# A change to a kernel

A Trainium2 kernel in raw Bass. Each change is traced through the code before it is run; then its result is given, and at the end why.

## The inputs

From the reference program:

~~~python
D_MODEL = 1024
BATCH = 1
SEQ = 256
DEPTH = 2
N_MIXERS = 2
N_HGRN_LAYERS = (DEPTH + 1) // 2
N_DSA_LAYERS = DEPTH // 2
HGRN_EXPAND = 128
HGRN_HEADS = D_MODEL // HGRN_EXPAND
HGRN_DK = HGRN_EXPAND
HGRN_DV = D_MODEL // HGRN_HEADS
HGRN_CHUNK = 32
ATT_HEADS = 16
ATT_HEAD_DIM = D_MODEL // ATT_HEADS
ATT_KV_HEADS = 2
ATT_GROUP = ATT_HEADS // ATT_KV_HEADS
IDX_HEADS = 8
IDX_HEAD_DIM = 64
TOPK_MAX = 256
Q_BLOCK = 128
DSA_SPLITS = (ATT_HEADS * ATT_HEAD_DIM, ATT_KV_HEADS * ATT_HEAD_DIM, ATT_KV_HEADS * ATT_HEAD_DIM,
              IDX_HEADS * IDX_HEAD_DIM, IDX_HEAD_DIM, IDX_HEADS)
DSA_IN_WIDTH = sum(DSA_SPLITS)
REL_BUCKETS = 32
REL_MAX_DIST = 128
D_FF = 2816
CONV_WIDTH = 3
EPS = 1e-6
NEG_BIG = -1e30
TINY = 1e-30
N_A_LAYERS = DEPTH // 2
N_B_LAYERS = DEPTH - N_A_LAYERS
CHUNK = 128
GMLP_HALF = 2 * D_MODEL
GMLP_GROUPS = 16
GMLP_GROUP_DIM = GMLP_HALF // GMLP_GROUPS
N_HEADS = 8
QK_NOPE = 128
QK_ROPE = 64
V_DIM = 128
KV_RANK = 256
Q_RANK = 512
def setup_inputs(seed=0):
    out = dict(first_inputs(seed))
    for name, value in second_inputs(seed + 1).items():
        if name != "x":
            out[name + "_2"] = value
    return out
def setup_inputs(seed=0):
    import zlib
    import numpy as np
    out = dict(_drawn_inputs(seed))
    spreads = {}
    factors = {'ffn_conv_b': 2.789,
     'ffn_post_g_2': 3.678,
     'mix_pre_g_2': 2.957,
     'gmlp_ln_g_2': 6.76,
     'gmlp_ln_b_2': 6.932,
     'gmlp_b_s_2': 4.459,
     'kv_norm_g_2': 4.174,
     'kv_a_norm_g_2': 4.549,
     'mla_q_norm_g_2': 8.0}
    for name, (base, spread) in spreads.items():
        noise = np.random.default_rng([zlib.crc32(name.encode()), seed]).standard_normal(out[name].shape)
        drawn = base * np.exp(spread * noise) if base else spread * noise
        out[name] = __import__('jax').numpy.asarray(drawn.astype(out[name].dtype))
    for name, factor in factors.items():
        out[name] = (out[name] * factor).astype(out[name].dtype)
    return out
~~~

## The kernel

This version passes the check below. Parts that the changes do not touch are left out, as marked.

~~~python
from contextlib import ExitStack
import numpy as np
import concourse.bass as bass
from concourse import mybir
ALU = mybir.AluOpType
ACT = mybir.ActivationFunctionType
F32 = mybir.dt.float32
F32R = mybir.dt.float32r
I32 = mybir.dt.int32
AX_X = mybir.AxisListType.X
P = 128
L = 256
TB = L // P
D = 1024
KT = D // P
FF = 2816
NF = FF // P
RING = 6
HI_AHEAD = 4
AHEAD = 3
# ... lines 21 to 36 left out
VROW = {}
_at = 0
for _name, _n in VECS:
    VROW[_name] = _at
# ... lines 41 to 76 left out
def two_blocks_kernel(nc, T, out):
# ... lines 78 to 137 left out
    with ExitStack() as ctx:
        def sb(name, shape, dt=F32):
            return ctx.enter_context(nc.sbuf_tensor(name, shape, dt))
# ... lines 141 to 146 left out
        x_hi, x_lo = x_both[:, :, 0, :], x_both[:, :, 1, :]
# ... lines 148 to 152 left out
        H = sb("H", [P, TB, D])
        SQ = sb("SQ", [P, KT, L])
# ... lines 155 to 164 left out
        ss = sb("ss", [P, 2])
        rt = sb("rt", [P, 2])
        warm = sb("warm", [P, 1])
        f_sq = sb("f_sq", [P, 2, 2])
        f_b = sb("f_b", [P, 2])
        f_rt = sb("f_rt", [P, 2])
# ... lines 171 to 176 stand in the diff
        eps6 = sb("eps6", [P, 1])
        eps5 = sb("eps5", [P, 1])
        toe_b = sb("toe_b", [NH_A, BUCKETS])
# ... lines 180 to 183 left out
        ps = ctx.enter_context(nc.psum_tensor("ps", [P, 8, 512], F32))
        toe_dram = nc.dram_tensor("toe_dram", [NH_A, ATT_W], F32).ap()
        def cut(at, *shape):
            n = int(np.prod(shape))
            v = A[:, at:at + n]
            if len(shape) == 2:
                return v.rearrange("p (a b) -> p a b", a=shape[0])
            if len(shape) == 3:
                return v.rearrange("p (a b c) -> p a b c", a=shape[0], b=shape[1])
            return v
        K1 = 1024
        lf, kk, qq, Qd = (cut(2 * n * K1, 8, L) for n in range(4))
        Vh, Gh, Fg = cut(8 * K1, 2, D), cut(10 * K1, 8, L), cut(12 * K1, 8, L)
# ... lines 197 to 241 left out
        vcol = lambda name, j: vec[:, VROW[name] + j:VROW[name] + j + 1]
        sq_flat = SQ[:, :, :].rearrange("p a b -> p (a b)")
        gain_rows = {"mid": cut(10 * K1, D), "p2": cut(11 * K1, D), "gp": cut(12 * K1, D), "p3": cut(10 * K1, D),
# ... lines 245 to 253 left out
        def S(name):
            if name not in sems:
                sems[name] = sem(name)
            return sems[name]
        chain_n = [0]
        a_chain_n = [0]
        def linked(dve, ins):
            chain_n[0] += 1
            ins.then_inc(chain, 1)
            dve.wait_ge(chain, chain_n[0])
# ... lines 264 to 269 left out
        GAINS_IN = {"mid": 32, "p2": 32, "gp": 48, "p3": 80, "p4": 80, "mp": 112, "p5": 112}
        BY_HALF = [(0, 0), (1, 0), (0, 1), (1, 1)]
        BY_ROWS = [(0, 0), (0, 1), (1, 0), (1, 1)]
# ... lines 273 to 282 left out
        def once(what, n, per=1, v=1):
            return S(what), per * TURNS.index(n) + v
        def rows_of(n, v):
            return S("h_rows"), sum(row_parts(m) for m in ROWS[:ROWS.index(n)]) + v
        def row_parts(n):
            return 6 if n in QUARTERS else 4
        def turned(n, v):
            return S("turned"), sum(8 if m in SLICED else 4 for m in TURNS[:TURNS.index(n)]) + v
        def tile(what, f, v):
            return S(what), v + NF * (f - 2 if what == "plain_gs" else f)
        def a_linked(act, ins):
            a_chain_n[0] += 1
            ins.then_inc(a_chain, 1)
            act.wait_ge(a_chain, a_chain_n[0])
# ... lines 297 to 305 left out
        def split_hi(act, c0, n=0):
# ... lines 307 to 312 left out
            nc.scalar.activation(w_hi[:, s, :], raw[:, s, :], ACT.Copy).then_inc(hi_done, 1)
        def split_lo(dve, c0, n=0):
            if c0 >= TOTAL:
                return
            s = c0 % RING
            dve.wait_ge(hi_done, c0 + 1 + RING * n)
            nc.vector.tensor_tensor(w_lo[:, s, :], raw[:, s, :], w_hi[:, s, :].bitcast(F32), ALU.subtract)\
                .then_inc(lo_done, 1)
# ... lines 321 to 326 left out
        def feat_tile(pe, o, c0, m0=0, K=KT, n=0, x_wait=None, xk=0):
# ... lines 328 to 336 left out
        def feat_pair(pe, o, c0, x_wait=None):
# ... lines 338 to 346 left out
        def tok_rows(pe, banks, c0, k, K, blocks=range(TB)):
# ... lines 348 to 355 left out
        def tok_rows_hi_first(pe, banks, c0, k, n):
            s = c0 % RING
            parts = [(ps[:, banks[2 * tb + hf], :], slice(tb * P, tb * P + P), slice(hf * 512, hf * 512 + 512)) for tb, hf in BY_ROWS]
            pe.wait_ge(*x_tiles("x_hi_done", n, k + 1))
# ... lines 360 to 367 left out
        ORDER = {n: BY_HALF if n in ("hgrn", "ffn0") else BY_ROWS for n in ENDS}
        def out_rows(pe, c0, hi, lo, first, last, name, part=(0, 1, 2, 3)):
            s = c0 % RING
            for i in part:
                tb, hf = ORDER[name][i]
# ... lines 373 to 378 left out
        def acc_complete(engine, name, i):
            if i < 3:
                engine.wait_ge(S("acc_bank"), 3 * ENDS.index(name) + i + 1)
            else:
                engine.wait_ge(used, start[name] + size[name])
        def pe_turn(pe, n):
            early = n in NORMED
            if n in SLICED:
                pe.wait_ge(*rows_of(n, 2))
                for k in range(KT):
                    turn_block(pe, n, k, 0)
                for k in range(4):
                    pe.wait_ge(*rows_of(n, 3 + k // 2))
                    turn_block(pe, n, k, 1).then_inc(S("turned"), 1)
                return
            if early:
                pe.wait_ge(*rows_of(n, 2))
                for k in range(KT):
                    turn_block(pe, n, k, 0)
            for q in range(4):
                pe.wait_ge(*rows_of(n, 3 + q if n in QUARTERS else 4 if q > 1 else 2 if n in ("ffn0", "ds") else 3))
# ... lines 400 to 402 left out
                mm.then_inc(S("turned"), 1)
        def turn_block(pe, n, k, tb):
            return pe.transpose(turn_at(n, k)[:, tb * P:tb * P + P], H[:, tb, k * P:k * P + P], c_ident)
        def turn_late(pe, n, k):
            pe.wait_ge(*rows_of(n, 3 + k // 2))
            pe.wait_ge(*x_tiles("x_lo_done", n, k - 3))
            turn_block(pe, n, k, 1).then_inc(S("turned"), 1)
        def turn_at(n, k):
# ... lines 411 to 422 stand in the diff
        def early_square(act, n):
            act.wait_ge(*rows_of(n, 2))
            row_square(act, 0)
        def root_table(act):
            nc.scalar.activation(warm[:, :], eps6[:, :], ACT.Sqrt)
        def act_roots(act, n):
            for tb in range(1 if n in NORMED else 0, TB):
                row_square(act, tb)
            row_root(act, n)
        def row_root(act, n):
            act.wait_ge(*once("row_sq", n, 2, 2))
            nc.scalar.activation(rt[:, :], ss[:, :], ACT.Sqrt, bias=eps6[:, 0:1], scale=1.0 / D).then_inc(S("row_root"), 1)
# ... lines 435 to 445 stand in the diff
            d.then_inc(S("diag_done"), 1)
        R_BANK = {n: {"gm": 0, "kv": 0}.get(n, 7) for n in TURNS}
        KV_BANK = (6, 7, 1)
        def pe_spread(pe, n):
            pe.wait_ge(*once("diag_done", n))
            for tb in range(TB):
                mm = pe.matmul(ps[:, R_BANK[n], tb * P:tb * P + P], ones[:, 0:P], diag[:, tb, :], start=True, stop=True)
            mm.then_inc(S("spread"), 1)
        def dve_spread(dve, n):
            dve.wait_ge(*once("spread", n))
            nc.vector.tensor_copy(R[:, :], ps[:, R_BANK[n], 0:L]).then_inc(S("r_done"), 1)
            dve.wait_ge(*once("r_done", n))
# ... lines 458 to 462 left out
        def act_post(act, n, name, factor=1.0):
            p = POST.index(n)
            for i, (tb, hf) in enumerate(BY_ROWS):
                acc_complete(act, name, i)
                nc.scalar.activation((gs, sl)[hf].rearrange("p a l -> p (a l)"), ps[:, 4 + 2 * tb + hf, :], ACT.Square,
                                     accum_out=f_sq[:, tb, hf:hf + 1]).then_inc(S("f_sq"), 1)
                if hf:
                    act.wait_ge(S("f_sq"), 4 * p + i + 1)
                    act.wait_ge(S("f_b"), 2 * p + tb + 1)
                    nc.scalar.activation(f_rt[:, tb:tb + 1], f_sq[:, tb, 1:2], ACT.Sqrt, bias=f_b[:, tb:tb + 1],
                                         scale=1.0 / (D * factor ** 2)).then_inc(S("f_rt"), 1)
        POST_NEXT = {"p2": "gm", "gp": "ffn3", "p3": "kv", "p4": "ml", "mp": "ffn5", "p5": "out"}
        def row_slices(tb, n):
            w = 256 if tb and n in QUARTERS else 512
            return [slice(a, a + w) for a in range(0, D, w)]
# ... lines 478 to 483 stand in the diff
                        dve.wait_ge(S("in_gain"), GAINS_IN[n])
                    dve.wait_ge(S("f_sq"), 4 * p + 2 * tb + hf + 1)
                    f = slice(hf * 512, hf * 512 + 512)
                    if not hf:
                        nc.vector.tensor_scalar(f_b[:, tb:tb + 1], f_sq[:, tb, 0:1], 1.0 / (D * factor ** 2), 1e-6 / factor ** 2,
                                                ALU.mult, ALU.add).then_inc(S("f_b"), 1)
                    nc.vector.tensor_tensor(sq_flat[:, tb * D + hf * 512:tb * D + hf * 512 + 512], ps[:, 4 + 2 * tb + hf, :], g[:, f],
                                            ALU.mult).then_inc(S("f_gain"), 1)
                dve.wait_ge(S("f_rt"), 2 * p + tb + 1)
                linked(dve, nc.vector.reciprocal(f_r[:, tb:tb + 1], f_rt[:, tb:tb + 1]))
                dve.wait_ge(S("f_gain"), 4 * p + 2 * tb + 2)
                for f in row_slices(tb, POST_NEXT[n]):
                    nc.vector.scalar_tensor_tensor(H[:, tb, f], sq_flat[:, tb * D:tb * D + D][:, f],
                                                   f_r[:, tb:tb + 1], H[:, tb, f], ALU.mult, ALU.add).then_inc(S("h_rows"), 1)
        FN = [f"ffn{f}" for f in range(6)]
# ... lines 499 to 522 left out
        def ffn_pe(pe, f):
            c0 = start[FN[f]]
            n_ = FN[f]
            conv = f < 2
            def up_part(i, n, i0):
                par = i0 % 2
                c = tile_chunk(c0, i0)
                for what, read in enumerate(("gate_read", "up_read")):
                    pe.wait_ge(lo_done, c + what + 1 + RING * n)
                    if f == 4 and i0 == 0:
                        if what == 0:
                            pe.wait_ge(*once("r_done", "kv"))
# ... lines 535 to 544 left out
            def first_tiles():
# ... lines 546 to 548 left out
                for j in range(KT + LAG):
                    if j < KT:
                        pe.wait_ge(*x_tiles("x_hi_done", n_, j + 1))
# ... lines 552 to 554 left out
                    if k >= 0:
                        pe.wait_ge(*x_tiles("x_lo_done", n_, k + 1))
                        if k < 4:
                            turn_late(pe, n_, k + 4)
# ... lines 559 to 563 left out
            def down_part(i, n, i0, c, part=(0, 1, 2, 3)):
                if 0 in part:
                    pe.wait_ge(lo_done, c + 1 + RING * n)
                    pe.wait_ge(*tile("hid_lo", f, i + 1))
                par = i0 % 2
                mm = out_rows(pe, c, h_hi[:, par, :], h_lo[:, par, :], i0 == 0, i0 == NF - 1, n_, part)
                if 3 in part:
                    mm.then_inc(used, 1)
            if f != 4:
                pe_turn(pe, n_)
            if n_ in SLICED:
# ... lines 575 to 583 stand in the diff
            if f != 4:
                pe.wait_ge(*once("r_done", n_))
            else:
                pe.wait_ge(S("kc_v"), 1)
            down_part(0, 0, 0, c0 + 6)
            with pe.Fori(1, 10) as n:
                for i0 in (3, 4):
                    up_part(2 * n + i0 - 2, n - 1, i0)
# ... lines 592 to 600 stand in the diff
                    down_part(21, 0, 21, c0 + 65, (2 * tb, 2 * tb + 1))
        def conv_col(name, f, tile):
            return vec[:, bass.ds(VROW["ffn_conv_w" if name != "b" else "ffn_conv_b"]
                                  + (f * 132 + name * 44 if name != "b" else f * 44) + tile, 1)]
        def ffn_act(act, f):
            c0 = start[FN[f]]
            n_ = FN[f]
            conv = f < 2
            def high(i, par):
                act.wait_ge(*tile("hid", f, i + 1))
                nc.scalar.activation(h_hi[:, par, :], hid[:, par, :], ACT.Copy).then_inc(S("hid_hi"), 1)
            def half(i, n, i0, what, dst, read, done):
# ... lines 613 to 615 left out
                nc.scalar.activation(dst[:, :], ps[:, 2 * (i0 % 2) + what, L:2 * L], ACT.Copy).then_inc(S(done), 1)
            def plain_it(i, n, i0):
                par = i0 % 2
# ... lines 619 to 624 stand in the diff
                if i0 > 0:
                    high(i - 1, 1 - par)
                half(i, n, i0, 1, ua, "up_read", "up_tap")
                if i0 > 1:
                    split_hi(act, c + 2, n)
            def it(i, n, i0):
                if not conv:
# ... lines 632 to 638 left out
                nc.scalar.activation(ga[:, :], gs[:, par, :], ACT.Identity, scale=conv_col(2, f, i),
                                     bias=conv_col("b", f, i)).then_inc(S("gate_tap"), 1)
# ... lines 641 to 644 left out
                split_hi(act, c + 1, n)
                act.wait_ge(*tile("up_read", f, i + 1))
                nc.scalar.activation(ua[:, :], us[:, :], ACT.Identity, scale=conv_col(2, f, NF + i),
# ... lines 648 to 654 stand in the diff
                if f == 4 and i == 0:
                    for j in range(2):
                        act.wait_ge(S("kc_c"), j + 1)
                        nc.scalar.activation(rtmp[:, j, :], cA[:, j, :], ACT.Square).then_inc(S("sq_act"), 1)
# ... lines 659 to 662 left out
            if not conv:
# ... lines 664 to 666 left out
            if conv:
                root_table(act)
            if f == 4:
                for j in range(2):
                    act.wait_ge(S("kc_n"), j + 1)
                    nc.scalar.activation(kc_hi[:, j, :], cA[:, j, :], ACT.Copy, scale=vcol("kv_a_norm_g_2", j)).then_inc(S("kc_hi"), 1)
# ... lines 673 to 678 left out
        def conv_dve(dve, f):
            c0 = start[FN[f]]
            def own(k, i, ins=None):
                if ins is not None:
                    ins.then_inc(S("conv_step"), 1)
                else:
                    dve.wait_ge(S("conv_step"), 3 * i + k + 3 * NF * f)
# ... lines 686 to 691 left out
            def up_second(i):
                own(-1, i)
                own(0, i, tap(us[:, :], ua, 2, NF + i - 1))
# ... lines 695 to 698 left out
            def it(i, n, i0):
# ... lines 700 to 706 left out
                split_lo(dve, c + AHEAD, n)
                if i0 > 0:
                    up_second(i)
                dve.wait_ge(*tile("gate_tap", f, i + 1))
                own(1, i, tap(gs[:, par, :], ga, 1, i))
                if i0 > 0:
# ... lines 713 to 723 stand in the diff
                it(i, 0, i)
            with dve.Fori(1, 10) as n:
                it(2 * n + 1, n - 1, 3)
                it(2 * n + 2, n - 1, 4)
            it(21, 0, 21)
            up_first(NF)
            up_second(NF)
            product(NF, 1)
        def plain_dve(dve, f):
            c0 = start[FN[f]]
            def it(i, n, i0):
# ... lines 735 to 744 stand in the diff
                    split_lo(dve, c + 2 + AHEAD, n)
                dve.wait_ge(*tile("silu", f, i + 1))
                nc.vector.tensor_tensor(ga[:, :], sl[:, par, :], R[:, :], ALU.mult).then_inc(S("plain_step"), 1)
# ... lines 748 to 750 left out
                nc.vector.tensor_tensor(hid[:, par, :], ps[:, 2 * par + 1, 0:L], ua[:, :], ALU.add).then_inc(S("up_read"), 1)
                dve.wait_ge(S("plain_step"), i + 1 + NF * (f - 2))
                dve.wait_ge(*tile("up_read", f, i + 1))
                nc.vector.tensor_tensor(hid[:, par, :], hid[:, par, :], ga[:, :], ALU.mult).then_inc(S("hid"), 1)
            for i in range(3):
                it(i, 0, i)
# ... lines 757 to 762 stand in the diff
            if f == 4:
                dve.wait_ge(S("kc_r"), 1)
                for j in range(2):
# ... lines 766 to 772 stand in the diff
            dve.wait_ge(used, start[FN[f]] + 64)
            low(dve, f, NF, 1)
            if f == 4:
                for j in range(2):
                    dve.wait_ge(S("kc_hi"), j + 1)
                    nc.vector.scalar_tensor_tensor(kc_lo[:, j, :], cA[:, j, :], vcol("kv_a_norm_g_2", j),
                                                   kc_hi[:, j, :].bitcast(F32), ALU.mult, ALU.subtract).then_inc(S("kc_lo"), 1)
            split_lo(dve, start[FN[f]] + (63 if f < 2 else 64) + AHEAD)
        vst = cut(10 * K1, VSTAGES, P)
# ... lines 782 to 792 left out
        def hgrn_pe(pe):
# ... lines 794 to 797 left out
            for tb in range(TB):
                pe.wait_ge(S(f"in_x{tb}"), 16)
                for q in range(4):
# ... lines 801 to 803 left out
                    if tb:
                        mm.then_inc(S("turned"), 1)
# ... lines 806 to 856 left out
            def value_rows(k, tb):
# ... lines 858 to 860 left out
                if tb == 0 and k == 0:
                    pe.wait_ge(S("vec_own"), 1)
                    pe.wait_ge(*once("r_done", "hg"))
# ... lines 864 to 896 left out
            def project(j):
                pe.wait_ge(S("hg_oxlo"), j // 2 + 1)
                pe.wait_ge(lo_done, c0 + 33 + j)
                out_rows(pe, c0 + 32 + j, x_hi[:, j, :], x_lo[:, j, :], j == 0, j == KT - 1, "hgrn").then_inc(used, 1)
# ... lines 901 to 920 left out
        def hgrn_act(act):
# ... lines 922 to 924 left out
            nc.scalar.activation(vec[:, 0:16], ps[:, 0, 0:16], ACT.Copy).then_inc(S("gain0"), 1)
# ... lines 926 to 936 left out
            def sigmoids(g):
# ... lines 938 to 940 left out
                nc.scalar.activation(flat(kk[:, hd, :]), flat(lf[:, hd, :]), ACT.Sigmoid, scale=-1.0).then_inc(S("hg_sig"), 1)
            def bounded(g):
# ... lines 943 to 947 left out
                for j in range(4 * g, 4 * g + 4):
                    nc.scalar.activation(kk[:, j, :], kk[:, j, :], ACT.Copy, scale=lbt[:, 3, j:j + 1]).then_inc(S("hg_k"), 1)
            for t in range(16):
                split_hi(act, c0 + t + HI_AHEAD)
                if t == 1:
                    act.wait_ge(S("vec_ps"), 2)
                    nc.scalar.activation(vec[:, 16:VSTAGES * P], ps[:, 5, 16:VSTAGES * P], ACT.Copy).then_inc(S("vec_own"), 1)
# ... lines 955 to 986 left out
            for b in range(4):
                nc.scalar.activation(Vh[:, b // 2, (b % 2) * 512:(b % 2) * 512 + 512], ps[:, 4 + b, :], ACT.Copy,
                                     scale=r_tok[:, b // 2:b // 2 + 1]).then_inc(S("hg_v"), 1)
# ... lines 990 to 994 left out
            def roots(hg):
                for tb in range(TB):
                    act.wait_ge(S("hg_o"), 2 * hg + tb + 1)
                    for i in range(4):
                        x = nc.scalar.activation(SQ[:, 4 * tb + i, 0:P], ps[:, 4 + 2 * hg + tb, i * P:i * P + P], ACT.Square,
                                                 accum_out=oss[:, 2 * hg + tb, i:i + 1])
                    x.then_inc(S("hg_oss"), 1)
                    act.wait_ge(S("hg_oss"), 2 * hg + tb + 1)
                nc.scalar.activation(oss[:, 2 * hg:2 * hg + 2, :], oss[:, 2 * hg:2 * hg + 2, :], ACT.Sqrt, bias=eps6[:, 0:1],
                                     scale=1.0 / P).then_inc(S("hg_ort"), 1)
# ... lines 1005 to 1164 left out
        def dve_residual(dve, name, h_sem):
            for i, (tb, hf) in enumerate(ORDER[name]):
                acc_complete(dve, name, i)
                f = slice(hf * 512, hf * 512 + 512)
                nc.vector.tensor_tensor(H[:, tb, f], H[:, tb, f], ps[:, 4 + 2 * tb + hf, :], ALU.add).then_inc(h_sem, 1)
# ... lines 1170 to 1214 left out
        def att_act(act, n, NH, per, c_out, between):
            for h in range(NH + 5):
# ... lines 1217 to 1223 left out
                if h < NH:
# ... lines 1225 to 1228 left out
                    nc.scalar.activation(pr[:, h % 4, 0:P], lg[:, h % 2, 0:P], ACT.Exp, bias=s_[:, 0:1], scale=-1.0,
                                         accum_out=s_[:, 2:3]).then_inc(S("at_exp"), 1)
                    nc.scalar.activation(pr[:, h % 4, P:ATT_W], lg[:, h % 2, P:ATT_W], ACT.Exp, bias=s_[:, 1:2], scale=-1.0,
                                         accum_out=s_[:, 3:4]).then_inc(S("at_exp"), 1)
# ... lines 1233 to 1416 left out
        def dsa_act(act):
# ... lines 1418 to 1420 left out
            nc.scalar.activation(ident_r, c_ident, ACT.Copy).then_inc(S("ident_r"), 1)
# ... lines 1422 to 1426 left out
            def read(t, dst):
                act.wait_ge(used, c0 + t + 1)
                nc.scalar.activation(dst, ps[:, DS_BANK(t), 0:L], ACT.Copy).then_inc(S("ds_fa"), 1)
            for t in range(DS_EARLY):
# ... lines 1431 to 1433 left out
                if t == 3:
                    act.wait_ge(S("ds_shift"), 1)
                    nc.scalar.activation(kIu[64:P, :], ps[64:P, 4, 0:L], ACT.Copy).then_inc(S("ds_ku"), 1)
# ... lines 1437 to 1439 left out
                if t == 9:
                    act.wait_ge(S("ds_vps"), 1)
                    act.wait_ge(S("ds_ones"), 1)
                    for tb in range(TB):
                        nc.scalar.activation(vA[:, tb, :, 0:64], ps[:, 4, tb * P:tb * P + P].rearrange("p (g d) -> p g d", g=2),
                                             ACT.Copy, scale=r_tok[:, tb:tb + 1]).then_inc(S("ds_v"), 1)
# ... lines 1446 to 1455 left out
            def turned_probs(j, i):
                act.wait_ge(S("at_tps"), 2 * j + i + 1)
                nc.scalar.activation(pTA[:, i, :], ps[:, 2, 0:ATT_W], ACT.Copy).then_inc(S("at_pt"), 1)
            for i in range(10):
                if 0 <= i - 2 < 8:
                    act.wait_ge(S("da_turn"), i - 1)
                    nc.scalar.activation(x_hi[:, i - 2, :], ps[:, 3, 0:L], ACT.Copy).then_inc(S("at_xhi"), 1)
# ... lines 1463 to 1477 left out
        def dsa_dve(dve):
# ... lines 1479 to 1483 left out
            nc.vector.tensor_scalar(sc, r_tok[:, :], -(64 ** -0.5), None, ALU.mult).then_inc(S("ds_sc"), 1)
# ... lines 1485 to 1487 left out
            def weigh(h):
# ... lines 1489 to 1494 left out
                for tb, w in ((0, slice(0, P)), (1, slice(P, ATT_W))):
                    nc.vector.scalar_tensor_tensor(IS[:, w], r[:, w], wI[:, tb, h:h + 1], (IS if h else c_caus)[:, w],
                                                   ALU.mult, ALU.add).then_inc(S("ds_is" if tb else "ds_is0"), 1)
# ... lines 1498 to 1523 left out
            nc.vector.tensor_tensor(mask_r, maskA, c_caus, ALU.add).then_inc(S("ds_mask"), 1)
# ... lines 1525 to 1542 left out
            def weigh_out(j):
                dve.wait_ge(S("at_ops"), j + 1)
                o = ps[:, 3, 0:4 * 65].rearrange("p (b i c) -> p b i c", b=TB, i=2)
                linked(dve, nc.vector.reciprocal(rc, o[:, :, :, 64]))
# ... lines 1547 to 1554 left out
            for i in range(1, 10):
                if 2 <= i < 8:
                    biased(i)
                if 0 <= i - 2 < 8:
                    dve.wait_ge(S("at_xhi"), i - 1)
                    nc.vector.tensor_tensor(x_lo[:, i - 2, :], ps[:, 3, 0:L], x_hi[:, i - 2, :].bitcast(F32), ALU.subtract)\
                        .then_inc(S("at_xlo"), 1)
                if 2 <= i < 8:
                    bounds(i)
                if i >= 2:
                    split_lo(dve, c0 + 16 + i)
# ... lines 1566 to 1587 stand in the diff
            c0 = start["gmlp"]
            pe_turn(pe, "gm")
            for hf in range(2):
                if hf:
                    pe.wait_ge(S("gm_wst"), 4)
                for k in range(KT):
                    c = c0 + 8 * hf + k
                    pe.wait_ge(lo_done, c + 1)
                    if not hf:
# ... lines 1597 to 1608 left out
            pe.wait_ge(*once("r_done", "gm"))
# ... lines 1610 to 1645 left out
        def gmlp_act(act):
# ... lines 1647 to 1649 left out
            def values(hf):
                act.wait_ge(used, c0 + 8 + 8 * hf)
                for tb in range(TB):
                    for q in range(2):
                        nc.scalar.activation(V2[:, tb, hf * D + q * 512:hf * D + q * 512 + 512], ps[:, V_BANKS[hf][2 * tb + q], :],
                                             ACT.Gelu_apprx_tanh, scale=r_tok[:, tb:tb + 1],
                                             accum_out=lnsum[:, tb, 2 * hf + q:2 * hf + q + 1]).then_inc(S("gm_v"), 1)
# ... lines 1657 to 1662 left out
            act.wait_ge(*once("row_r", "gm"))
# ... lines 1664 to 1668 left out
            def high(g):
                act.wait_ge(S("gm_g"), g + 1)
                nc.scalar.activation(gated(g)[0], hid[:, g % 2, :], ACT.Copy).then_inc(S("gm_ghi"), 1)
# ... lines 1672 to 1697 left out
        def gmlp_dve(dve):
# ... lines 1699 to 1715 left out
            def layer_norm(q, part=range(6)):
# ... lines 1717 to 1719 left out
                for n in part:
# ... lines 1721 to 1726 left out
                    else:
                        dve.wait_ge(S("gm_step"), 4 * q + tb + 3)
                        nc.vector.tensor_tensor(v[tb], v[tb], lnb[:, w], ALU.add).then_inc(S("gm_ln"), 1)
            def front(g):
# ... lines 1731 to 1733 left out
                nc.vector.tensor_tensor(sv[:, :].rearrange("p (b t) -> p b t", b=TB),
                                        ps[:, g % 4, 0:L].rearrange("p (b t) -> p b t", b=TB), b, ALU.add).then_inc(S("gm_sv"), 1)
# ... lines 1736 to 1772 left out
        def dve_rope(dve, n, i, x, bank):
# ... lines 1774 to 1779 left out
            nc.vector.tensor_tensor(x, rtmp[:, 0, :], rtmp[:, 1, :], ALU.add).then_inc(S(f"{n}_rope"), 1)
# ... lines 1781 to 1786 left out
                pe.wait_ge(*x_tiles("x_hi_done", "kv", k + 1))
# ... lines 1788 to 1832 left out
                dve.wait_ge(*x_tiles("x_hi_done", "ffn4", k + 1))
# ... lines 1834 to 1929 left out
        def mla_act(act):
            c0 = start["mla"]
            def value_rows(n):
                act.wait_ge(used, c0 + n + 1)
                for tb in range(TB):
                    nc.scalar.activation(vm[:, tb, n * 512:n * 512 + 512], ps[:, 6 * n + tb, :], ACT.Copy).then_inc(S("kv_v"), 1)
# ... lines 1936 to 1941 left out
            for t in range(4):
                split_hi(act, c0 + 2 + t + HI_AHEAD)
                act.wait_ge(S("mq_c"), t + 1)
                nc.scalar.activation(SQ[:, t, :], cA[:, t, :], ACT.Square).then_inc(S("sq_act"), 1)
            def key(h):
                act.wait_ge(used if h % 4 == 3 else S("kv_part"), c0 + 7 + h // 4 if h % 4 == 3 else 3 * (h // 4) + h % 4 + 1)
                nc.scalar.activation(kn[:, h, :], ps[:, 4 + h % 4, 0:L], ACT.Copy).then_inc(S("kv_kn"), 1)
# ... lines 1949 to 1951 left out
            nc.scalar.activation(RT[:, :], ps[:, 0, 0:L], ACT.Sqrt, bias=eps6[:, 0:1], scale=1.0 / 512).then_inc(S("root_done"), 1)
            key(2)
            key(3)
            for j in range(4):
                act.wait_ge(S("mq_n"), j + 1)
                nc.scalar.activation(x_hi[:, 4 + j, :], cA[:, j, :], ACT.Copy, scale=vcol("mla_q_norm_g_2", j)).then_inc(S("x_hi_done"), 1)
# ... lines 1958 to 1960 left out
            for t in range(4):
# ... lines 1962 to 1964 left out
                nc.scalar.activation(qr[:, t, :], ps[:, t, 0:L], ACT.Copy).then_inc(S("ml_rin"), 1)
                if t == 3:
                    split_hi(act, c0 + 9 + HI_AHEAD)
            def query(h):
# ... lines 1969 to 1971 left out
                nc.scalar.activation(qn[:, h, :], ps[:, QN_BANK[h], 0:L], ACT.Copy).then_inc(S("ml_q"), 1)
# ... lines 1973 to 1981 left out
        def mla_dve(dve):
# ... lines 1983 to 1995 left out
            def query_low(j):
                dve.wait_ge(*x_tiles("x_hi_done", "mq", j + 1))
# ... lines 1998 to 2038 left out
        def _(sp):
# ... lines 2040 to 2044 left out
            for tb in range(TB):
                sp.dma_start(H[:, tb, :], T["x"][0, tb * P:tb * P + P, :]).then_inc(S(f"in_x{tb}"), 16)
# ... lines 2047 to 2055 left out
            for i, (tb, hf) in enumerate(BY_ROWS):
                sp.wait_ge(*rows_of("out", i + 1))
# ... lines 2058 to 2061 left out
        def _(pool):
# ... lines 2063 to 2081 left out
            pool.wait_ge(*rows_of("ffn0", 4))
            pool.wait_ge(S("toe_d"), 16)
            pool.dma_start(toe, bass.AP(tensor=toe_dram.tensor, offset=0, ap=[[1, P], [ATT_W, NH_A], [1, L]]))\
                .then_inc(S("in_toe"), 16)
            nc.gpsimd.memset(A[:, 8 * K1:8 * K1 + 260], 1.0).then_inc(S("ds_ones"), 1)
            def gain(n, src):
                pool.dma_start(gain_rows[n], src.broadcast_to([P, D])).then_inc(S("in_gain"), 16)
# ... lines 2089 to 2095 stand in the diff
            pool.wait_ge(S("gm_wps"), 4)
            pool.dma_start(bsB.rearrange("p a b -> p (a b)"), T["gmlp_b_s_2"].rearrange("a g t -> a (g t)").broadcast_to([P, 2048]))\
                .then_inc(S("in_ln"), 16)
            pool.wait_ge(S("gm_ln"), 8)
            gain("gp", T["mix_post_g_2"][0:1, :])
            pool.wait_ge(*rows_of("ffn3", row_parts("ffn3")))
            gain("p3", T["ffn_post_g_2"][0, 1:2])
            gain("p4", T["ffn_post_g_2"][1, 0:1])
            pool.wait_ge(*rows_of("kv", row_parts("kv")))
            gain("mp", T["mix_post_g_2"][1:2, :])
            pool.wait_ge(S("kc_v"), 1)
            nc.gpsimd.tensor_tensor(R2[:, :], RT[:, :], mhalf[:, 0:1].broadcast_to([P, L]), ALU.pow).then_inc(S("kc_r"), 1)
            pool.wait_ge(*rows_of("ml", row_parts("ml")))
            gain("p5", T["ffn_post_g_2"][1, 1:2])
        @block.scalar
        def _(act):
            hgrn_act(act)
            act_turned(act, "ffn0", lambda j: ("ffn_norm", j), start["ffn0"])
            ffn_act(act, 0)
# ... lines 2115 to 2123 stand in the diff
            gmlp_act(act)
            act_turned(act, "ffn3", lambda j: ("ffn_pre_g_2", 8 + j), start["ffn3"])
            ffn_act(act, 3)
            act_post(act, "p3", "ffn3", 0.5)
            early_square(act, "kv")
# ... lines 2129 to 2131 left out
            early_square(act, "ml")
            mla_act(act)
            act_turned(act, "ffn5", lambda j: ("ffn_pre_g_2", 24 + j), start["ffn5"])
# ... lines 2135 to 2137 left out
        def _(dve):
            hgrn_dve(dve)
            dve_turned(dve, "ffn0", lambda j: ("ffn_norm", j))
            ffn_dve(dve, 0)
            dve_residual(dve, "ffn0", S("h_rows"))
            split_lo(dve, start["dsa"] + 1)
# ... lines 2144 to 2153 stand in the diff
            split_lo(dve, start["gmlp"] + 2)
            gmlp_dve(dve)
            dve_turned(dve, "ffn3", lambda j: ("ffn_pre_g_2", 8 + j))
            ffn_dve(dve, 3)
            dve_post(dve, "p3", "ffn3", 0.5)
            dve_turned(dve, "kv", lambda j: ("kv_norm_g_2", j), range(4))
            split_lo(dve, start["kv"] + 2)
            dve_turned(dve, "kv", lambda j: ("kv_norm_g_2", j), range(4, KT))
# ... lines 2162 to 2165 left out
            dve_turned(dve, "ml", lambda j: ("mix_pre_g_2", 8 + j))
            mla_dve(dve)
            dve_turned(dve, "ffn5", lambda j: ("ffn_pre_g_2", 24 + j))
# ... lines 2169 to 2205 left out
~~~

## The check

Each version is built for the chip and then run in the instruction-level simulator with its race detector on. The run must end, and the outputs must be finite and agree with the reference within bounds. A version can fail by a data race, a semaphore race, a deadlock, NaN or inf, wrong values, a read of memory that it has not written, or a refusal by the build. The simulator fills memory that was never written with NaN and refuses most reads of bytes that still belong to an earlier tile.

## Change 1, to the kernel above

~~~diff
--- before.py
+++ after.py
@@ -171,6 +171,7 @@
         f_r = sb("f_r", [P, 2])
         r_tok = sb("r_tok", [P, 2])
         r2_tok = sb("r2_tok", [P, 2])
+        mgain = sb("mgain", [P, KT])
         vec = sb("vec", [P, VSTAGES * P])
         cst = sb("cst", [P, CCOLS])
         ones = sb("ones", [P, L])
@@ -411,12 +412,14 @@
             if n in SLICED:
                 return ps[:, 2 + k % 4, (k // 4) * L:(k // 4) * L + L]
             return ps[:, 2 + k // 2 if n in NORMED else TURN_BANK[k // 2], (k % 2) * L:(k % 2) * L + L]
+        def gain_col(g):
+            return vcol(*g) if isinstance(g, tuple) else mgain[:, g:g + 1]
         def act_turned(act, n, gain, free):
             if free:
                 act.wait_ge(used, free)
             for k in range(KT):
                 act.wait_ge(*turned(n, k + 1 if n in SLICED else k // 2 + 1))
-                nc.scalar.activation(x_hi[:, k, :], turn_at(n, k), ACT.Copy, scale=vcol(*gain(k))).then_inc(S("x_hi_done"), 1)
+                nc.scalar.activation(x_hi[:, k, :], turn_at(n, k), ACT.Copy, scale=gain_col(gain(k))).then_inc(S("x_hi_done"), 1)
         def row_square(act, tb):
             nc.scalar.activation(sq_flat[:, tb * D:tb * D + D], H[:, tb, :], ACT.Square, accum_out=ss[:, tb:tb + 1])\
                 .then_inc(S("row_sq"), 1)
@@ -435,11 +438,13 @@
         def dve_turned(dve, n, gain, part=range(KT)):
             for k in part:
                 dve.wait_ge(*x_tiles("x_hi_done", n, k + 1 if n in SLICED else 2 * (k // 2) + 2))
-                nc.vector.scalar_tensor_tensor(x_lo[:, k, :], turn_at(n, k), vcol(*gain(k)), x_hi[:, k, :].bitcast(F32),
+                nc.vector.scalar_tensor_tensor(x_lo[:, k, :], turn_at(n, k), gain_col(gain(k)), x_hi[:, k, :].bitcast(F32),
                                                ALU.mult, ALU.subtract).then_inc(S("x_lo_done"), 1)
         def dve_roots(dve, n):
             dve.wait_ge(*once("row_root", n))
             nc.vector.reciprocal(r_tok[:, :], rt[:, :]).then_inc(S("row_r"), 1)
+            dve_diag(dve, n)
+        def dve_diag(dve, n):
             dve.wait_ge(*once("row_r", n))
             for tb in range(TB):
                 d = nc.vector.tensor_scalar(diag[:, tb, :], c_ident, r_tok[:, tb:tb + 1], None, ALU.mult)
@@ -478,6 +483,8 @@
         def dve_post(dve, n, name, factor=1.0):
             p = POST.index(n)
             g = gain_rows[n]
+            if n == "p2":
+                dve.wait_ge(S("mid_dve"), 4)
             for tb in range(TB):
                 for hf in range(2):
                     if not hf and not tb:
@@ -575,9 +582,11 @@
                 first_tiles()
             else:
                 up_part(0, 0, 0)
-            if f != 4:
+            if f not in (2, 4):
                 pe_spread(pe, n_)
             up_part(1, 0, 1)
+            if f == 2:
+                pe_spread(pe, n_)
             if f == 4:
                 pe_sum(pe, "kc", ps[:, 7, 0:L], 2, rtmp)
             up_part(2, 0, 2)
@@ -592,9 +601,14 @@
                     down_part(2 * n + i0 - 4, n - 1, i0 - 2, tile_chunk(c0, i0) + 2)
             up_part(21, 0, 21)
             down_part(19, 0, 19, c0 + 63)
-            if conv:
+            if f == 0:
                 down_part(20, 0, 20, c0 + 64)
                 down_part(21, 0, 21, c0 + 65)
+            elif f == 1:
+                down_part(20, 0, 20, c0 + 64, (0, 1, 2))
+                down_part(21, 0, 21, c0 + 65, (0, 1))
+                down_part(20, 0, 20, c0 + 64, (3,))
+                down_part(21, 0, 21, c0 + 65, (2, 3))
             else:
                 for tb in range(TB):
                     down_part(20, 0, 20, c0 + 64, (2 * tb, 2 * tb + 1))
@@ -619,6 +633,8 @@
                 c = tile_chunk(c0, i0) + HI_AHEAD
                 split_hi(act, c, n)
                 half(i, n, i0, 0, us, "gate_read", "gate_tap")
+                if f == 2 and i0 == 0:
+                    mid_second_root(act)
                 split_hi(act, c + 1, n)
                 act.wait_ge(*tile("plain_gs", f, i + 1))
                 nc.scalar.activation(sl[:, par, :], gs[:, par, :], ACT.Silu).then_inc(S("silu"), 1)
@@ -648,7 +664,9 @@
                                      bias=conv_col("b", f, NF + i)).then_inc(S("up_tap"), 1)
                 if i0 > 1:
                     split_hi(act, c + 2, n)
-            if f != 4:
+            if f == 2:
+                mid_roots_act(act)
+            elif f != 4:
                 act_roots(act, n_)
             for i in range(3):
                 it(i, 0, i)
@@ -713,11 +731,14 @@
                     product(i, 1 - par)
                 own(1, i)
                 tap(gs[:, par, :], ga, 2, i).then_inc(S("conv_gs"), 1)
-                split_lo(dve, c + 1 + AHEAD, n)
+                if i0 < NF - 1:
+                    split_lo(dve, c + 1 + AHEAD, n)
                 if i0 > 0:
                     low(dve, f, i, 1 - par)
                 dve.wait_ge(used, gate_at + 1)
                 nc.vector.tensor_tensor(us[:, :], ps[:, 2 * par + 1, 0:L], R[:, :], ALU.mult).then_inc(S("up_read"), 1)
+                if i0 == NF - 1:
+                    split_lo(dve, c + 1 + AHEAD, n)
                 if 1 < i0 < NF - 1:
                     split_lo(dve, c + 2 + AHEAD, n)
             for i in range(3):
@@ -735,10 +756,14 @@
                 par = i0 % 2
                 c = tile_chunk(c0, i0)
                 gate_at = c + 1 + RING * n
-                split_lo(dve, c + AHEAD, n)
+                if f != 2 or i0:
+                    split_lo(dve, c + AHEAD, n)
                 dve.wait_ge(*tile("gate_tap", f, i + 1))
                 nc.vector.tensor_tensor(gs[:, par, :], ps[:, 2 * par, 0:L], us[:, :], ALU.add).then_inc(S("gate_read"), 1)
                 split_lo(dve, c + 1 + AHEAD, n)
+                if f == 2 and i0 == 0:
+                    mid_roots_dve(dve)
+                    dve_spread(dve, "ffn2")
                 dve.wait_ge(*tile("gate_read", f, i + 1))
                 nc.vector.tensor_tensor(gs[:, par, :], gs[:, par, :], R[:, :], ALU.mult).then_inc(S("plain_gs"), 1)
                 if i0 > 1:
@@ -757,6 +782,8 @@
                 if f == 4 and i == 1:
                     dve.wait_ge(S("sum_done"), 1)
                     nc.vector.tensor_scalar(RT[:, :], ps[:, 7, 0:L], 1.0 / 256, 1e-6, ALU.mult, ALU.add).then_inc(S("kc_v"), 1)
+                if f == 2 and i == 2:
+                    mid_rows(dve)
             with dve.Fori(1, 10) as n:
                 it(2 * n + 1, n - 1, 3)
                 it(2 * n + 2, n - 1, 4)
@@ -766,7 +793,7 @@
                     nc.vector.tensor_tensor(cA[:, j, :], cA[:, j, :], R2[:, :], ALU.mult).then_inc(S("kc_n"), 1)
             it(21, 0, 21)
         def ffn_dve(dve, f):
-            if f != 4:
+            if f not in (2, 4):
                 dve_roots(dve, FN[f])
                 dve_spread(dve, FN[f])
             (conv_dve if f < 2 else plain_dve)(dve, f)
@@ -1566,22 +1593,50 @@
                 if 0 <= i - 1 < 8:
                     weigh_out(i - 1)
             dve_residual(dve, "dsa", S("h_rows"))
-        def mid_act(act):
+        mid_junk = cut(0, 4, D)
+        def mid_square(act, tb):
+            nc.scalar.activation(mid_junk[:, 2 * tb, :], H[:, tb, :], ACT.Square, accum_out=ss[:, tb:tb + 1]).then_inc(S("row_sq"), 1)
+            act.wait_ge(S("mid_hg"), tb + 1)
+            nc.scalar.activation(mid_junk[:, 2 * tb + 1, :], sq_flat[:, tb * D:tb * D + D], ACT.Square, accum_out=f_sq[:, tb, 0:1])\
+                .then_inc(S("mid_act"), 1)
+        def mid_first(act):
+            act.wait_ge(*rows_of("ffn2", 2))
+            mid_square(act, 0)
+        def mid_roots_act(act):
+            mid_square(act, 1)
+            row_root(act, "ffn2")
+        def mid_second_root(act):
+            act.wait_ge(S("mid_dve"), 2)
+            nc.scalar.activation(f_rt[:, :], f_b[:, :], ACT.Sqrt, bias=eps6[:, 0:1], scale=1.0 / D).then_inc(S("mid_act"), 1)
+        def mid_product(pool, tb):
+            pool.wait_ge(*rows_of("ffn2", 6 if tb else 2))
+            nc.gpsimd.tensor_tensor(sq_flat[:, tb * D:tb * D + D], H[:, tb, :], gain_rows["mid"], ALU.mult).then_inc(S("mid_hg"), 1)
+        def mid_residual(dve):
+            fn, fp = VROW["final_norm"], VROW["ffn_pre_g_2"]
+            nc.vector.tensor_tensor(mgain[:, :], vec[:, fn:fn + KT], vec[:, fp:fp + KT], ALU.mult).then_inc(S("mid_dve"), 1)
+            for i, (tb, hf) in enumerate(BY_ROWS):
+                acc_complete(dve, "ffn1", i)
+                w = 256 if tb else 512
+                for a in range(0, 512, w):
+                    f = slice(hf * 512 + a, hf * 512 + a + w)
+                    nc.vector.tensor_tensor(H[:, tb, f], H[:, tb, f], ps[:, 4 + 2 * tb + hf, a:a + w], ALU.add).then_inc(S("h_rows"), 1)
+                if i == 1:
+                    split_lo(dve, start["ffn2"] + 1)
+        def mid_roots_dve(dve):
+            dve.wait_ge(*once("row_root", "ffn2"))
+            linked(dve, nc.vector.reciprocal(f_r[:, :], rt[:, :]))
+            linked(dve, nc.vector.tensor_tensor(f_b[:, :], f_r[:, :], f_r[:, :], ALU.mult))
+            dve.wait_ge(S("mid_act"), 2)
+            nc.vector.tensor_tensor(f_b[:, :], f_b[:, :], f_sq[:, :, 0], ALU.mult).then_inc(S("mid_dve"), 1)
+            dve.wait_ge(S("mid_act"), 3)
+            linked(dve, nc.vector.reciprocal(r2_tok[:, :], f_rt[:, :]))
+            nc.vector.tensor_tensor(r_tok[:, :], r2_tok[:, :], f_r[:, :], ALU.mult).then_inc(S("row_r"), 1)
+            dve_diag(dve, "ffn2")
+        def mid_rows(dve):
+            dve.wait_ge(*turned("ffn2", 8))
             for tb in range(TB):
-                act.wait_ge(S("h4"), 2 * tb + 2)
-                a_linked(act, nc.scalar.activation(sq_flat[:, tb * D:tb * D + D], H[:, tb, :], ACT.Square, accum_out=ss[:, tb:tb + 1]))
-                nc.scalar.activation(rt[:, tb:tb + 1], ss[:, tb:tb + 1], ACT.Sqrt, bias=eps6[:, 0:1], scale=1.0 / D)\
-                    .then_inc(S("mid_root"), 1)
-        def mid_dve(dve):
-            dve_residual(dve, "ffn1", S("h4"))
-            dve.wait_ge(S("h4"), 4)
-            dve.wait_ge(S("in_gain"), GAINS_IN["mid"])
-            for tb in range(TB):
-                dve.wait_ge(S("mid_root"), tb + 1)
-                linked(dve, nc.vector.reciprocal(f_r[:, tb:tb + 1], rt[:, tb:tb + 1]))
-                for f in row_slices(tb, "ffn2"):
-                    nc.vector.scalar_tensor_tensor(H[:, tb, f], H[:, tb, f], f_r[:, tb:tb + 1], gain_rows["mid"][:, f],
-                                                   ALU.mult, ALU.mult).then_inc(S("h_rows"), 1)
+                nc.vector.tensor_scalar(H[:, tb, :], sq_flat[:, tb * D:tb * D + D], f_r[:, tb:tb + 1], None, ALU.mult)\
+                    .then_inc(S("mid_dve"), 1)
         def gated(g):
             return (h_hi[:, g, :], h_lo[:, g, :]) if g < 2 else (x_hi[:, g % KT, :], x_lo[:, g % KT, :])
         def gmlp_pe(pe):
@@ -2089,7 +2144,9 @@
             pool.wait_ge(*rows_of("ffn1", 4))
             gain("mid", T["final_norm"].rearrange("(a d) -> a d", a=1))
             gain("p2", T["ffn_post_g_2"][0, 0:1])
-            pool.wait_ge(*rows_of("ffn2", row_parts("ffn2")))
+            pool.wait_ge(S("in_gain"), GAINS_IN["mid"])
+            for tb in range(TB):
+                mid_product(pool, tb)
             pool.dma_start(WS, T["gmlp_w_s_2"][0].rearrange("g t c -> t g c")).then_inc(S("in_ws"), 16)
             pool.dma_start(lng, T["gmlp_ln_g_2"].broadcast_to([P, 2048])).then_inc(S("in_ln"), 16)
             pool.dma_start(lnb, T["gmlp_ln_b_2"].broadcast_to([P, 2048])).then_inc(S("in_ln"), 16)
@@ -2115,9 +2172,9 @@
             dsa_act(act)
             act_turned(act, "ffn1", lambda j: ("ffn_norm", 8 + j), start["ffn1"])
             ffn_act(act, 1)
-            mid_act(act)
-            early_square(act, "ffn2")
-            act_turned(act, "ffn2", lambda j: ("ffn_pre_g_2", j), start["ffn2"])
+            mid_first(act)
+            act.wait_ge(S("mid_dve"), 1)
+            act_turned(act, "ffn2", lambda j: j, start["ffn2"])
             ffn_act(act, 2)
             act_post(act, "p2", "ffn2", 0.5)
             early_square(act, "gm")
@@ -2144,10 +2201,11 @@
             dsa_dve(dve)
             dve_turned(dve, "ffn1", lambda j: ("ffn_norm", 8 + j))
             ffn_dve(dve, 1)
-            mid_dve(dve)
-            split_lo(dve, start["ffn2"] + 1)
-            dve_turned(dve, "ffn2", lambda j: ("ffn_pre_g_2", j))
+            mid_residual(dve)
+            dve_turned(dve, "ffn2", lambda j: j, range(4))
             split_lo(dve, start["ffn2"] + 2)
+            dve_turned(dve, "ffn2", lambda j: j, range(4, KT))
+            split_lo(dve, start["ffn2"] + 3)
             ffn_dve(dve, 2)
             dve_post(dve, "p2", "ffn2", 0.5)
             dve_turned(dve, "gm", lambda j: ("mix_pre_g_2", j))
~~~

### Trace

1. Hunks in order.
- `mgain` [P, 8] is added: 32 bytes per partition.
- `gain_col` lets `act_turned` and `dve_turned` take a column of `vec` or `mgain`.
- `dve_diag` is split out of `dve_roots`; `dve_post` for "p2" waits `mid_dve` 4.
- PE, f=2: `pe_spread` (bank 7) moves after `up_part(1)`.
- PE, f=1: the last down parts run as 20(0,1,2), 21(0,1), 20(3), 21(2,3).
- ACT, f=2: `mid_roots_act` replaces `act_roots`; `mid_second_root` enters tile 0.
- Conv DVE: at tile 21 one `split_lo` moves after the up read.
- Plain DVE, f=2: the first `split_lo` leaves tile 0; roots and spread enter tile 0; `mid_rows` follows tile 2.
- `mid_act` and `mid_dve` are replaced by helpers over `mid_junk` = A[0:4096], `sq_flat`, `ss`, `f_sq`, `f_b`, `f_rt`, `f_r`, with semaphores `mid_hg`, `mid_act`, `mid_dve`.
- Pool computes `mid_product` before the WS, lng and lnb DMAs; the ACT and DVE call lists follow.

2. Arithmetic. With x the residual, g the final norm and fr = 1/rms(x), h = x·g·fr. `f_b` = fr²·sum((xg)²); `f_rt` = sqrt(`f_b`/D + eps); `r_tok` = `r2_tok`·fr. The transposed raw x is scaled by g·g_pre and later by R from `r_tok`, which is h·r2·g_pre. `mid_rows` stores `sq_flat`·fr = h for the residual. The algebra agrees with the removed form.

3. Counts. `mid_residual` gives 2 increments for tb 0 and 2+2 for tb 1, six in all. `turn_late(7)` waits 3+3 = 6, so the six quarters fit the sliced path. `row_sq` gets one from each `mid_square`, two in all, as `row_root` wants. `mid_act`: 1, 2 from the squares, 3 from the second root. `mid_dve`: 1 mgain, 2 `f_b`, 3 and 4 `mid_rows`. `turned("ffn2", 8)` is right if ffn2 is in SLICED; that list is left out, but the six-part scheme and `first_tiles` with `turn_late` agree with it.

4. Tail of ffn1 on PE. Tile 21 is chunks c0+61 and 62, down 19 is 63, down 20 is 64, down 21 is 65. 20(0,1,2) waits lo 65, and 21(0,1) waits lo 66 and `hid_lo` 22. Part (3,) skips those waits but follows 20(0,…) on the same queue. `used` rises only with part 3, so chunk 64 stays held until its last matmul. Each bank still gets 20 before 21. Does anything need `used` between them? DVE waits `used, start[FN[f]] + 64`, which down 19 meets. No cycle.

5. The moved `split_lo(c+1+AHEAD)` at tile 21 is chunk c0+65. It now waits behind `used` c+2 = chunk 62. PE's `up_part(21)` needs lo up to chunk 62, and down 19 needs chunk 63, split in tile 20 as 58+2+3. Chunk 65 is first needed by down 21. The lo order 64, 65, 66 is kept.

6. Banks at the seam. `acc_complete` lets DVE read banks 4, 5, 6 as `acc_bank` rises, and 7 on `used`. PE's transposes go to banks 2 to 5 after `rows_of(n, 2)`, when DVE has finished 4 and 5 while it still reads 6 and 7. Different banks, so the collision rule of the Trainium skill's PSUM page is met. `turn_late` into a bank waits for the `x_lo` that read it. `pe_spread` writes bank 7 after `up_part(1)`; DVE left bank 7 before row 6, and `down_part(0)` waits `r_done`.

7. Chunk splits into ffn2. DVE splits start+1 after residual 1, start+2 between the x_lo halves, start+3 before `ffn_dve`; tile 0 skips start+3 and takes start+4. `up_part(1)` needs start+2 and start+3, ready without the roots. ACT's plain tile 0 begins at `split_hi(start+4)`, and `hi_done` counts in chunk order, so start+2 and start+3 must be split in ffn1's tail, partly left out.

8. Tile 0 of ffn2 as a possible cycle. ACT: `split_hi(c0+4)`, gate half, then wait `mid_dve` 2. DVE: wait `gate_tap`, gate add, split c0+4 (available), wait `row_root` (issued before tile 0) and `mid_act` 2, increment `mid_dve` to 2, wait `mid_act` 3. ACT answers with the root. DVE then makes the diagonal and waits `spread`. PE reaches it after `up_part(1)`, on banks 2 and 3 freed by the eight `x_lo`. `up_part(2)` follows the spread. No cycle.

9. Same-engine dependencies on DVE, which the Trainium skill's Vector page says DRAIN does not make safe. `f_r` and `f_b` are `linked`; `f_b` times `f_sq` follows that; `r2_tok` is linked; `dve_diag` waits `row_r`. `mgain` is read by DVE after `x_hi_done`, and ACT waited `mid_dve` 1 before producing it. `mid_rows` reads `f_r` after its link. `dve_post` waits `mid_dve` 4 before touching H, `sq_flat` and `f_r`.

10. H and `sq_flat` across engines. Does `mid_square(1)` read H rows without a row wait? It stands after `act_turned`, whose last wait is `turned` 8, behind row 6. Its second read waits `mid_hg` 2. `mid_rows` overwrites H after `turned` 8 (PE reads) and after `mid_act` 2 in tile 0 (ACT reads, and Pool's through `mid_hg`). `f_b` and `f_rt` are recycled by the post only after `mid_act` 3 and the later `f_b` count.

11. Pool product. `in_gain` 32 covers both gains, so `gain_rows["mid"]` is complete. All operands are SBUF, legal for GpSimd. ACT waits it through `mid_hg` and Pool waits only rows and gains, so `mid_first` cannot block it.

12. Arena. `mid_junk` covers A[0:4096]. DSA's users precede the ffn1 rows, hence `rows_of("ffn2", 2)`. The open point is the WS, lng and lnb DMAs: they are issued after row 6 but with no wait on `mid_square(1)`, which may still be writing A[2048:4096], nor on `mid_hg` 2, so Pool may still be reading A[10·K1:11·K1]. Whether their destinations overlap either range is in left-out lines; the printed ones show no overlap. `p2` at 11·K1 stays live across those DMAs in both versions.

13. `VROW["final_norm"]` needs an entry in VECS, also left out; the passing code loads final_norm only as a row. A missing entry would stop the build. `vec` itself is complete from hgrn on.

14. Weighing. Every traced count closes and no wait cycle appears. The riskiest new access is `mid_rows` rewriting H in place, closed by `dve.wait_ge(*turned("ffn2", 8))` with `dve.wait_ge(S("mid_act"), 2)` before it. Remaining doubt, in order: a VECS entry missing at build, then a race of the Pool DMAs with `mid_junk` or the mid gain. Neither is shown by a printed line, so a pass is the forecast.

Verdict before the run: it passes the check (chance of passing: 67 in 100).

### Result

The version passed the check. It also gave the right result on a Trainium2 chip.

## Why change 1 passed

A near version deadlocked:

~~~text
DeadlockException: Deadlock detected!
simulate(): machine quiescent with 18 timeline(s) still parked — deadlock:
  Core 0: DVE waits for ACT, ACT waits for DVE.
  The program has branches, so an instruction said to be still to come may never run.
  Core 0: DVE is stuck at I-4518 (TensorTensor, kernel.py:760): gate_tap (Sem165) is 44 and must be >= 45. ACT I-1997 (Activation, kernel.py:630) would add 1, but comes 3 instructions after I-1992, where ACT is stuck; 23 more instructions would add to it.
[cut]
~~~

From that version to this one:

~~~diff
--- before.py
+++ after.py
@@ -634,4 +634,6 @@
                 split_hi(act, c, n)
                 half(i, n, i0, 0, us, "gate_read", "gate_tap")
+                if f == 2 and i0 == 0:
+                    mid_second_root(act)
                 split_hi(act, c + 1, n)
                 act.wait_ge(*tile("plain_gs", f, i + 1))
@@ -1604,4 +1606,5 @@
             mid_square(act, 1)
             row_root(act, "ffn2")
+        def mid_second_root(act):
             act.wait_ge(S("mid_dve"), 2)
             nc.scalar.activation(f_rt[:, :], f_b[:, :], ACT.Sqrt, bias=eps6[:, 0:1], scale=1.0 / D).then_inc(S("mid_act"), 1)
~~~

The riskiest place is the handshake in tile 0 of ffn2. DVE runs `mid_roots_dve(dve)` only after its gate add, which waits `*tile("gate_tap", f, i + 1)`: 1 + 22·2 = 45. ACT supplies that increment in `half(i, n, i0, 0, us, "gate_read", "gate_tap")`. The second square root needs `act.wait_ge(S("mid_dve"), 2)`, an increment that `mid_roots_dve` makes.

The rule comes from the code: a wait must not stand in an in-order queue before the instruction its supplier needs. This version calls `mid_second_root(act)` after that `half`. ACT adds `gate_tap` 45, DVE passes the gate add, meets `row_root` and `mid_act` 2 (both issued by `mid_roots_act` before the tile), raises `mid_dve` to 2, and ACT answers with `mid_act` 3.

In the near version the wait and root sat at the end of `mid_roots_act`, before tile 0. The message shows DVE at I-4518 with `gate_tap` 44, needing 45, and ACT's I-1997, which would add it, behind stuck I-1992. I-1992 is likely the root waiting for `mid_dve` 2; the message prints no semaphore for it. The differing lines are this wait's place.

PE adds no cycle: `pe_spread` stands after `up_part(1, 0, 1)` and before `up_part(2, 0, 2)`.

The trace in hindsight. The forecast was right. Step 8 decided it: it followed `gate_tap`, `mid_dve` 2 and `mid_act` 3 in queue order, the very cycle the near version fell into. Step 14 names `mid_rows` as the riskiest access, though the near run points at step 8's handshake.

Step 13 is false in "loads final_norm only as a row": no hunk touches VECS, yet `VROW["final_norm"]` built, so the name was already there. The pass settles that doubt.

Step 12's doubt rested on left-out destinations of the WS, lng and lnb DMAs; the race detector reported nothing in this run, and the chip result was right. Steps 3 and 7 leaned on left-out lists and lines (SLICED, the tail's `split_hi` calls); the pass agrees with both.

To carry over. When a scalar chain is moved inside a pipelined tile loop, check that a wait on one engine stands after every instruction that the other engine needs before it can raise that semaphore.
